# A change to a kernel

A Trainium2 kernel in Tile. Each change is traced through the code before it is run; then its result is given, and at the end why.

## The inputs

From the reference program:

~~~python
D_MODEL = 1024
BATCH = 1
SEQ = 256
DEPTH = 2
GRID_W = 64
CTX_LEN = 256
N_MIXERS = 2
N_A_LAYERS = (DEPTH + 1) // 2
N_B_LAYERS = DEPTH // 2
D_FF = 2816
N_MOD = 9
EPS = 1e-6
ROPE_BASE = 10000.0
Q_BLOCK = 128
NEG_INF = -1e30
A_HEADS = 8
A_HEAD_DIM = 64
A_V_DIM = 2 * A_HEAD_DIM
A_QKV_COLS = 3 * A_HEADS * A_V_DIM
A_WIDTH = A_HEADS * A_V_DIM
B_Q_HEADS = 16
B_KV_HEADS = 4
B_HEAD_DIM = 64
B_GROUP = B_Q_HEADS // B_KV_HEADS
B_QKV_COLS = (B_Q_HEADS + 2 * B_KV_HEADS) * B_HEAD_DIM
B_WIDTH = B_Q_HEADS * B_HEAD_DIM
WINDOW = 128
BAND_BLOCK = 128
N_BRANCH = 4
A_HEADS_2 = 4
A_HEAD_DIM_2 = 128
A_WIDTH_2 = A_HEADS_2 * A_HEAD_DIM_2
IDX_HEADS = 4
IDX_DIM = 64
TOPK_MAX = 256
CB_WIDTH = 512
CB_CONV = 31
CC_WIDTH = 512
CC_CONV = 3
SB_HEADS = 4
SB_HEAD_DIM = 128
SB_WIDTH = SB_HEADS * SB_HEAD_DIM
FFN_CONV = 3
ROPE_THETA = 500000.0
ROT_FRACTION_DIV = 4
BLOCK_Q = 128
NORM_EPS = 1e-6
N_IN = sum(SPLIT_SIZES)
_drawn_inputs = setup_inputs
def setup_inputs(seed=0):
    out = dict(first_inputs(seed))
    for name, value in second_inputs(seed + 1).items():
        if name != "x":
            out[name + "_2"] = value
    return out
def setup_inputs(seed=0):
    import zlib
    import numpy as np
    out = dict(_drawn_inputs(seed))
    spreads = {}
    factors = {'b_q_gain': 6.836,
     'b_k_gain': 6.495,
     'b_sink': 8.0,
     'g_qa_2': 7.305,
     'g_ka_2': 6.951,
     'g_kidx_2': 3.006,
     'cb_conv_b_2': 2.858,
     'cb_ln_b_2': 5.791}
    for name, (base, spread) in spreads.items():
        noise = np.random.default_rng([zlib.crc32(name.encode()), seed]).standard_normal(out[name].shape)
        drawn = base * np.exp(spread * noise) if base else spread * noise
        out[name] = __import__('jax').numpy.asarray(drawn.astype(out[name].dtype))
    for name, factor in factors.items():
        out[name] = (out[name] * factor).astype(out[name].dtype)
    return out
~~~

## The kernel

This version passes the check below. Parts that the changes do not touch are left out, as marked.

~~~python
import math
from contextlib import ExitStack, contextmanager
import numpy as np
import concourse.bass as bass
import concourse.tile as tile
from concourse import mybir
from concourse._compat import with_exitstack
F32 = mybir.dt.float32
F32R = mybir.dt.float32r
I32 = mybir.dt.int32
AF = mybir.ActivationFunctionType
OP = mybir.AluOpType
AX = mybir.AxisListType
D = 1024
NC = 8
L = 256
DFF = 2816
NH = DFF // 128
EPS = 1e-6
NEG = -1e30
LAM_INIT = 0.8 - 0.6 * math.exp(-0.3 * 0)
W_IN_AQ, W_IN_AK, W_IN_AV = 0, 512, 1024
W_IN_IDX = 1536
W_IN_GA, W_IN_GB = 1860, 2372
W_IN_CB, W_IN_CC, W_IN_CX = 2884, 3396, 3908
W_IN_SQ, W_IN_SK, W_IN_SV = 4420, 4932, 5444
W_IN_GATE = 5956
ALL = [getattr(mybir.EngineType, e) for e in ("DVE", "Activation", "PE", "SP")]
# ... lines 29 to 33 left out
C_ID, C_COS, C_SIN, C_BAND, C_TRI, C_NEG, C_INV = 0, 128, 256, 384, 640, 768, 896
C_COLS = 896 + 24
def shape_constants():
# ... lines 37 to 57 left out
    return t
class Act:
    def __init__(s, room, n, T):
        s.per = 1024 // T
        m = (n + s.per - 1) // s.per
        s.hi = [room((128, s.per, T), F32R) for _ in range(m)]
        s.lo = [room((128, s.per, T), F32R) for _ in range(m)]
    def pair(s, k, sl=slice(None)):
        i, j = divmod(k, s.per)
        return s.hi[i][:, j, sl], s.lo[i][:, j, sl]
class Net:
    def __init__(s, ctx, tc, A, out):
        s.tc, s.nc, s.A, s.out = tc, tc.nc, A, out
        s.n = 0
        pool = lambda name, bufs, **k: ctx.enter_context(tc.tile_pool(name=name, bufs=bufs, **k))
        s.cp = pool("const", 1)
        s.rp = pool("raw", 3)
        s.wp = pool("wparts", 4)
        s.hp = pool("h", 8)
        s.tp = pool("tmp", 4)
        s.sp = pool("small", 8)
        s.mp = pool("misc", 2)
        s.pp = pool("psum", 4, space=bass.MemoryType.PSUM)
        s.late = ExitStack()
        s.cls = "m"
        s.turns = True
        s.bg, s.seen, s.turn, s.every = [], [None, None], 0, 1
    @contextmanager
    def side(s, cls):
        was, s.cls = s.cls, cls
        yield
        s.cls = was
    @contextmanager
    def phase(s, big, tp=1, ts=1, tu=1, **more):
        with s.tc.tile_pool(name=s.nm("phase"), bufs=1) as s.ph:
            s.bufs = dict(big=big, tp=tp, ts=ts, tu=tu, **more)
            yield
            assert not s.bg or all(c == "m" for _, c in s.bg)
    def nm(s, p):
        s.n += 1
        return f"{p}{s.n}"
    def const(s, shape, dt=F32, name="c"):
        n = s.nm(name)
        return s.cp.tile(shape, dt, name=n, tag=n)
    def room(s, tag):
        return lambda shape, dt=F32: s.ph.tile(list(shape), dt, name=s.nm(tag), tag=tag, bufs=s.bufs[tag])
    def big(s, shape, dt=F32):
        return s.room("big")(shape, dt)
    def tmp(s, shape=(128, 512), dt=F32):
        if s.cls == "m":
            return s.tp.tile(list(shape), dt, name=s.nm("tmp"), tag="tm")
        return s.room("t" + s.cls)(shape, dt)
    def small(s, shape, dt=F32):
        return s.sp.tile(list(shape), dt, name=s.nm("sm"), tag="s" + s.cls, bufs=8)
    def ps(s, shape=(128, 512), cls=None):
        cls = cls or s.cls
        return s.pp.tile(list(shape), F32, name=s.nm("ps"), tag="p" + cls, bufs=dict(m=3, p=1, s=2, u=2)[cls])
    def hact(s, n, T):
        return Act(lambda shape, dt: s.hp.tile(list(shape), dt, name=s.nm("h"), tag="h"), n, T)
    def act(s, n, T):
        return Act(s.big, n, T)
    def beside(s, gen, cls="s"):
        s.bg.append((gen, cls))
        return gen
    @contextmanager
    def behind(s, *engines):
        left, found = set(engines), []
        for ins in reversed(s.nc.cur_bb.bb.instructions):
            if not left:
                break
            if ins.engine in left:
                left.remove(ins.engine)
                found.append(ins)
        with ExitStack() as stack:
            for ins in found:
                stack.enter_context(s.tc.issue_after(ins))
            yield
    def pinned(s, gen, *engines):
        while True:
            with s.behind(*engines):
                if next(gen, s) is s:
                    return
            yield
    def step(s, i=0):
        gen, cls = s.bg.pop(i)
        with s.side(cls):
            if next(gen, s) is not s:
                s.bg.insert(len(s.bg) if s.turns else i, (gen, cls))
    def pause(s):
        for _ in range(4):
            yield
    def pump(s):
        s.turn += 1
        for mine in (False, True):
            at = [i for i, (_, cls) in enumerate(s.bg) if (cls == "p") == mine]
            if at and not (mine and s.turn % s.every):
                s.step(at[0])
    def finish(s, gen, until=lambda: False):
        while not until():
            at = [i for i, (g, _) in enumerate(s.bg) if g is gen]
            if not at:
                return
            s.step(at[0])
    def raw(s, src):
        shape = list(src.shape)
        t = s.rp.tile(shape, F32, name=s.nm("raw"), tag="raw")
        s.nc.sync.dma_start(t, src)
        return t
    def wparts(s, view):
        shape = list(view.shape)
        hi = s.wp.tile(shape, F32R, name=s.nm("whi"), tag="whi")
        lo = s.wp.tile(shape, F32R, name=s.nm("wlo"), tag="wlo")
        s.nc.scalar.activation(hi, view, AF.Copy)
        s.nc.vector.tensor_tensor(lo, view, hi.bitcast(F32), OP.subtract)
        return hi, lo
    def mm3(s, o, a, b, first, last):
        mm = s.nc.tensor.matmul
        mm(o, a[0], b[0], start=first, stop=False)
        mm(o, a[0], b[1], start=False, stop=False)
        mm(o, a[1], b[0], start=False, stop=last)
    def split_sb(s, dst, src):
        hi, lo = dst
        s.nc.scalar.activation(hi, src, AF.Copy)
        s.nc.vector.tensor_tensor(lo, src, hi.bitcast(F32), OP.subtract)
    def weights(s, w, row0, K, col0, ncols):
        step, pstep = 2048 // K, 1024 // K
        for c0 in range(0, ncols, step):
            n = min(step, ncols - c0)
            raw = s.raw(w[row0:row0 + 128 * K, col0 + c0:col0 + c0 + n].rearrange("(k p) n -> p k n", p=128))
            for p0 in range(0, n, pstep):
                yield (c0 + p0,) + s.wparts(raw[:, :, p0:min(p0 + pstep, n)])
    def lin_t(s, w, row0, K, col0, ncols, x, T, cb):
        for c0, hi, lo in s.weights(w, row0, K, col0, ncols):
            for j in range(hi.shape[2] // 128):
                o = s.ps((128, T))
                js = slice(j * 128, (j + 1) * 128)
                for k in range(K):
                    s.mm3(o, (hi[:, k, js], lo[:, k, js]), x.pair(k), k == 0, k == K - 1)
                cb(c0 // 128 + j, o)
                s.pump()
# ... lines 198 to 200 left out
        def run(i, st):
            if i == len(parts):
                parts.append(next(come))
            if i not in o:
                o[i] = s.ps((128, 2 * L))
            sl = slice(st * L, (st + 1) * L)
            _, hi, lo = parts[i]
            for k in range(NC):
                s.mm3(o[i][:, sl], (hi[:, k, :], lo[:, k, :]), x.pair(k, sl), k == 0, k == NC - 1)
            if not st:
                (on_u if i > 1 else on_g)(i % 2, o[i])
            s.pump()
# ... lines 213 to 219 left out
        pair = [lambda sl, a=a, k=k: a.pair(k, sl) for a, n in x for k in range(n)]
        gen = iter(())
# ... lines 222 to 237 left out
    def drain(s, gen):
        for _ in gen:
            pass
    def lin_n(s, x, groups, *jobs, between=()):
        parts, outs = [], []
        for w, col0, ncols, _ in jobs:
            kk = 2048 // ncols if ncols in (256, 512) else 4
            kp = kk // 2
            views = []
            for k0 in range(0, NC, kk):
                raw = s.raw(w[128 * k0:128 * (k0 + kk), col0:col0 + ncols].rearrange("(k p) n -> p k n", p=128))
                for kq in range(0, kk, kp):
                    views.append((k0 + kq, raw[:, kq:kq + kp, :]))
            parts.append(views)
            outs.append({})
        def run(i, g, ti, k0, hi, lo):
            if g not in outs[i]:
                outs[i][g] = s.ps((128, len(groups[g]), jobs[i][2]))
            mm, o, t = s.nc.tensor.matmul, outs[i][g][:, ti, :], groups[g][ti]
            for j in range(hi.shape[1]):
                k = k0 + j
                a = x.pair(k, slice(t * 128, (t + 1) * 128))
                mm(o, a[0], hi[:, j, :], start=k == 0, stop=False)
                mm(o, a[0], lo[:, j, :], start=False, stop=False)
                mm(o, a[1], hi[:, j, :], start=False, stop=k == NC - 1)
        def done(i):
            with s.side("p"):
                jobs[i][3]([outs[i][g] for g in range(len(groups))])
            for g in groups:
                for _ in g:
                    s.pump()
        if all(len(g) == 1 for g in groups):
            for i in range(len(jobs)):
                for k0, v in parts[i]:
                    hi, lo = s.wparts(v)
                    for g in range(len(groups)):
                        run(i, g, 0, k0, hi, lo)
                done(i)
            return
        ready = [[(k0,) + s.wparts(v) for k0, v in p] for p in parts]
        for g in range(len(groups)):
            if g == 1:
                s.drain(between)
            for i in range(len(jobs)):
                for ti in range(len(groups[g])):
                    for part in ready[i]:
                        run(i, g, ti, *part)
                if g == len(groups) - 1:
                    done(i)
    def rsqrt(s, m, n):
        v = s.nc.vector
        y, a = s.small((128, n)), s.small((128, n))
        yi = y.bitcast(I32)
        v.tensor_scalar(yi, m.bitcast(I32), 1, None, op0=OP.logical_shift_right)
        v.tensor_scalar(yi, yi, -1.0, float(0x5F3759DF), op0=OP.mult, op1=OP.add)
        for _ in range(3):
            v.tensor_tensor(a, y, y, OP.mult)
            v.scalar_tensor_tensor(a, a, -0.5, m, op0=OP.mult, op1=OP.mult)
            v.scalar_tensor_tensor(y, a, 1.5, y, op0=OP.add, op1=OP.mult)
        return y
    def mean_eps(s, src, n, scale=1.0):
        m = s.small((128, n))
        s.nc.vector.tensor_scalar(m, src, scale, EPS, op0=OP.mult, op1=OP.add)
        return m
    def col_sums(s, src, w, more=None):
        o = s.ps((128, 2, 2), "s")
        for t in range(2):
            sl = slice(t * 128, (t + 1) * 128)
            s.nc.tensor.matmul(o[:, t, :], src[:, sl], w, start=True, stop=more is None)
            if more is not None:
                s.nc.tensor.matmul(o[:, t, :], more[:, sl], w, start=False, stop=True)
        return o[:, :, 0]
    def row_bcast(s, y):
        o = s.ps((128, L), "s")
        for t in range(2):
            s.nc.tensor.transpose(o[:, t * 128:(t + 1) * 128], y[:, t:t + 1].to_broadcast([128, 128]), s.ident)
        return o
    def square_sums(s, src, n, w):
        acc = s.mp.tile([128, L], F32, name=s.nm("acc"), tag="acc")
        for c in range(n - 1):
            q = acc if c == 0 else s.tmp((128, L))
            s.nc.scalar.activation(q, src(c), AF.Square)
            if c:
                s.nc.vector.tensor_tensor(acc, acc, q, OP.add)
        q = s.tmp((128, L))
        s.nc.scalar.activation(q, src(n - 1), AF.Square)
        return s.col_sums(acc, w, q)
    def watch(s, st):
        s.seen[st] = []
    def see(s, st, c):
        if s.seen[st] is None:
            return
        first = not s.seen[st]
        q = s.mp.tile([128, L], F32, name=s.nm("acc"), tag="acc") if first else s.tmp((128, L))
        s.nc.scalar.activation(q, s.X[st][:, c, :], AF.Square)
        if len(s.seen[st]) == 2:
            acc, last = s.seen[st]
            s.nc.vector.tensor_tensor(acc, acc, last, OP.add)
            s.seen[st].pop()
        s.seen[st].append(q)
    def x_rstd(s, st):
        if s.seen[st] is None:
            s.watch(st)
            for c in range(NC):
                s.see(st, c)
        sums = s.col_sums(s.seen[st][0], s.mean_d, s.seen[st][1])
        s.seen[st] = None
        return s.rsqrt(s.mean_eps(sums, 2), 2)
# ... lines 346 to 360 left out
    def norm_begun(s, *a):
        gen = s.norm_mod(*a)
        next(gen)
        return gen
    def norm_gain(s, g):
        v = s.nc.vector
        raw, h = s.hact(NC, L), s.hact(NC, L)
# ... lines 368 to 373 left out
        r = s.mp.tile([128, 2], F32, name=s.nm("rstd"), tag="rstd")
        v.tensor_copy(r, y)
        rp = s.row_bcast(y)
        rb = s.mp.tile([128, L], F32, name=s.nm("rb"), tag="rb")
        s.nc.scalar.activation(rb, rp, AF.Copy)
        def scaled():
            for c in range(NC):
                t = s.tmp((128, L))
                v.scalar_tensor_tensor(t, s.X[0][:, c, :], g[:, c:c + 1], rb, op0=OP.mult, op1=OP.mult)
                s.split_sb(h.pair(c), t)
                yield
        return raw, r, rb, h, s.beside(scaled(), "m")
    def add_gated(s, l, j):
        def add(m, o, st):
            s.mod_ready(l, j)
            x = s.X[st][:, m, :]
            s.nc.vector.scalar_tensor_tensor(x, o, s.mods[l][:, j * 8 + m, st:st + 1], x, op0=OP.mult, op1=OP.add)
            s.see(st, m)
        return add
    def by_stream(s, T, add):
        def cb(m, o):
            for st in range(T // L):
                add(m, o[:, st * L:(st + 1) * L], st)
        return cb
    def add_plain(s, m, o, scale=1.0):
        x = s.X[0][:, m, :]
        s.nc.vector.scalar_tensor_tensor(x, o, scale, x, op0=OP.mult, op1=OP.add)
        s.see(0, m)
    def ffn(s, first, h, more, T, wg, gcol, wu, ucol, wo, pre, mul, cb, tail=None):
        groups = [[0, 1]] + [list(range(a, a + 4)) for a in range(2, NH, 4)]
        last = None
# ... lines 405 to 410 left out
                def on_g(j, o):
                    got[j] = pre(g[c0 + j], o, head)
                def on_u(j, o):
                    t = s.tmp((128, T))
                    mul(t, got[j], o, head)
                    s.split_sb(a.pair(c0 + j), t)
# ... lines 417 to 431 left out
    def silu_t(s, c, o, head):
        t = s.tmp((128, o.shape[1]))
        s.nc.scalar.activation(t, o, AF.Silu)
        return t
    def mul_t(s, dst, g, u, head):
        s.nc.vector.tensor_tensor(dst, g, u, OP.mult)
    def ffn_mod(s, h, ready, T, l, j, wi, wo, after=None):
        add = s.add_gated(l, j + 2)
        nxt = tail = None
        if after:
            nxt = s.hact(NC, T)
            tail = add, lambda: s.norm_mod(nxt, 1, *after)
        with s.phase(big=8):
            s.ffn(h, h, ready, T, wi, 0, wi, DFF, wo, s.silu_t, s.mul_t, s.by_stream(T, add), tail)
        return nxt, after and s.norm_begun(nxt, 0, *after)
    def load_rows(s, items):
        total = sum(a.shape[0] for _, a in items)
        store = s.const((128, total), name="cols")
        at = 0
# ... lines 451 to 466 left out
        at = 0
        for cur, n in batches:
            st = s.mp.tile([128, 128], F32, name=s.nm("rows"), tag="rows")
# ... lines 470 to 477 left out
    def bcast_rows(s, name, ap, n, t=None):
        if t is None:
            t = s.const((128, n), name=name)
        s.nc.sync.dma_start(t, bass.AP(tensor=ap.tensor, offset=ap.offset, ap=[[0, 128], [1, n]]))
        return t
    def setup(s):
        nc, A, v = s.nc, s.A, s.nc.vector
        s.col, s.half, s.gain, s.rope = {}, {}, {}, {}
        s.K = s.const((128, C_COLS), name="K")
        nc.sync.dma_start(s.K[:, C_ID:C_COS], A["consts"][:, C_ID:C_COS])
        s.ident = s.K[:, C_ID:C_ID + 128]
        xp = s.late.enter_context(s.tc.tile_pool(name="xctx", bufs=1))
        s.X = [s.const((128, NC, L), name="X"), xp.tile([128, NC, L], F32, name="Xc")]
# ... lines 491 to 499 left out
        for _ in rows:
# ... lines 501 to 508 left out
    def load_x(s):
        nc, A = s.nc, s.A
        for _ in range(2):
            next(s.ada_gen[0])
        tiles = []
        for st, name in ((1, "ctx"), (0, "x")):
            for t in range(2):
                raw = s.wp.tile([128, D], F32, name=s.nm("x"), tag="whi")
# ... lines 517 to 519 left out
        for _ in s.late_rows[0]:
            pass
        for st, raw in ((1, tiles[:2]), (0, tiles[2:])):
# ... lines 523 to 528 left out
    def store_x(s):
        nc = s.nc
        ot = [s.rp.tile([128, D], F32, name=s.nm("raw"), tag="raw") for _ in range(2)]
        for c in range(0, NC, 4):
            for t in range(2):
                o = s.ps((128, 4, 128))
                for cc in range(4):
                    nc.tensor.transpose(o[:, cc, :], s.X[0][:, c + cc, t * 128:(t + 1) * 128], s.ident)
                nc.vector.tensor_copy(ot[t][:, c * 128:(c + 4) * 128], o.rearrange("p c q -> p (c q)"))
                nc.sync.dma_start(s.out[0, t * 128:(t + 1) * 128, c * 128:(c + 4) * 128],
                                  ot[t][:, c * 128:(c + 4) * 128])
    def ada(s, l):
        nc, w = s.nc, s.A["ada_w"][l]
        mod, bias = s.mods[l], s.col[f"ada_b{l}"]
        for G in range(5):
            n = 2048 if G < 4 else 1024
            q = n // 4
            kk = 2048 // n
            o = s.ps((128, q))
            for k0 in range(0, NC, kk):
                raw = s.raw(w[128 * k0:128 * (k0 + kk), 2048 * G:2048 * G + n].rearrange("(k p) n -> p k n", p=128))
                for kj in range(kk):
                    k = k0 + kj
                    for j in range(4):
                        nc.tensor.matmul(o[32 * j:32 * j + 32, :], s.csil[:, k, :], raw[:, kj, j * q:(j + 1) * q],
                                         start=k == 0, stop=k == NC - 1)
                for _ in range(2 if G > 1 or l else 1):
                    yield
            t = s.tmp((128, q))
            nc.vector.tensor_copy(t, o)
            if G or l:
                yield
            nb = q // 128
            o2 = s.ps((128, nb, 128))
            for b in range(nb):
                nc.tensor.transpose(o2[:, b, :], t[:, b * 128:(b + 1) * 128], s.ident)
            nj = n // 128
            dst = mod[:, 16 * G:16 * G + nj, :].rearrange("p (j b) t -> p b j t", b=nb)
            b_ap = bias[:, 16 * G:16 * G + nj].rearrange("p (j b) -> p b j", b=nb)
            for st in range(2):
                nc.vector.tensor_tensor(dst[:, :, :, st], o2.rearrange("p b (j q) -> p b j q", q=32)[:, :, :, st],
                                        b_ap, OP.add)
            for jm in range(2 * G, min(2 * G + 2, 9)):
                mv = mod[:, 8 * jm:8 * jm + 8, :]
                if jm % 3 == 1:
# ... lines 574 to 578 left out
    def mod_ready(s, l, j):
        while s.ada_at[l] <= j // 2:
            with s.side("m"):
                next(s.ada_gen[l])
    def head_tables(s):
# ... lines 584 to 586 left out
        for m in "ab":
            for x in "qk":
                key = m + x
                g = s.bcast_rows("g" + key, A[f"{m}_{x}_gain"], 64)
                if x == "q":
                    v.tensor_scalar(g, g, 64 ** -0.5, None, op0=OP.mult)
                c = s.const((128, 2, 64), name="rc")
                sn = s.const((128, 2, 64), name="rs")
                v.tensor_tensor(c, cos, g[:, None, :].to_broadcast([128, 2, 64]), OP.mult)
                g3 = g.rearrange("p (a b n) -> p a b n", a=2, b=2)
                for t in range(2):
# ... lines 598 to 600 left out
                                           op0=OP.mult, op1=OP.mult)
                    v.tensor_tensor(d4[:, :, 1, :], s4[:, :, 1, :], g3[:, :, 0, :], OP.mult)
                s.rope[key] = (c, sn)
                s.gain[key] = g
                yield
        s.sink = s.bcast_rows("sink", A["b_sink"], 16)
        lv = s.bcast_rows("lam", A["a_lambda"], 256, s.mp.tile([128, 256], F32, name="lam", tag="rb"))
        pr = s.mp.tile([128, 2, 64], F32, name="lamp", tag="rows")
        l4 = lv.rearrange("p (a b n) -> p a b n", a=2, b=2)
        v.tensor_tensor(pr, l4[:, :, 0, :], l4[:, :, 1, :], OP.mult)
        e = s.const((128, 2), name="lame")
        v.tensor_reduce(e, pr, axis=AX.X, op=OP.add)
        nc.scalar.activation(e, e, AF.Exp)
        s.neg_lam = s.const((128, 1), name="nlam")
        v.scalar_tensor_tensor(s.neg_lam, e[:, 1:2], -LAM_INIT, e[:, 0:1], op0=OP.add, op1=OP.subtract)
        s.subln = s.const((128, 1), name="subln")
        v.tensor_scalar(s.subln, s.col["subln"], 1.0 - LAM_INIT, None, op0=OP.mult)
    def head_norm(s, banks, nh, dh, r=None):
        v = s.nc.vector
        n = len(banks) * nh
        ss = s.small((128, n))
        for i, b in enumerate(banks):
            q = s.tmp((128, nh, dh))
            s.nc.scalar.activation(q, b, AF.Square)
            v.tensor_reduce(ss[:, i * nh:(i + 1) * nh], q, axis=AX.X, op=OP.add)
        if r is None:
            y = s.rsqrt(s.mean_eps(ss, n, 1.0 / dh), n)
        else:
            r2, m = s.small((128, len(banks))), s.small((128, n))
            v.scalar_tensor_tensor(r2, r, 1.0 / dh, r, op0=OP.mult, op1=OP.mult)
            for i in range(len(banks)):
                sl = slice(i * nh, (i + 1) * nh)
                v.tensor_scalar(m[:, sl], ss[:, sl], r2[:, i:i + 1], EPS, op0=OP.mult, op1=OP.add)
            y = s.rsqrt(m, n)
# ... lines 635 to 638 left out
    def unload(s, bank):
        x = s.tmp((128, 2, 4, 64))
        s.nc.scalar.activation(x, bank.rearrange("p t (h d) -> p t h d", d=64), AF.Copy)
        return x
    def scale_heads(s, x, r):
        x = x.rearrange("p t h d -> p (t h) d")
        s.nc.vector.tensor_tensor(x, x, r[:, :, None].to_broadcast([128, 8, 64]), OP.mult)
    def rope_lat(s, x, key, out):
        v = s.nc.vector
        c, sn = s.rope[key]
        u = s.tmp((128, 2, 4, 64))
        for t in range(2):
# ... lines 651 to 657 left out
            v.tensor_tensor(out(t), u[:, t], x[:, t], OP.add)
    def gain_ctx(s, x, key, out):
        for t in range(2):
            s.nc.vector.tensor_tensor(out(t), x[:, t], s.gain[key][:, None, :].to_broadcast([128, 4, 64]), OP.mult)
    def mixer_a(s, h, ready, after):
        nc, A, v = s.nc, s.A, s.nc.vector
        w, wo = A["a_w_qkv"][0], A["a_w_o"][0]
        add = s.add_gated(0, 5)
        G = [[2, 3], [0, 1]]
        gens = []
        def done(pr):
            for gen in gens[pr][:2]:
                s.finish(gen)
            return gens[pr][2]
        def out(pr):
            oact = done(pr)
            s.lin_t(wo, 256 * pr, 2, 0, D, oact, 512, s.by_stream(512, add))
# ... lines 675 to 696 left out
            def on_v(outs):
                for i, st in enumerate((1, 0)):
                    nc.scalar.activation(vt[:, 2 * st:2 * st + 2, :], outs[i], AF.Copy)
# ... lines 700 to 708 left out
        for gen, g in zip(gens[3], got):
            s.finish(gen, lambda: g)
        nxt = s.hact(NC, 512)
        def mid():
            gen = s.beside(s.norm_mod(nxt, 1, *after), "m")
            done(3)
            s.finish(gen)
            return iter(())
        s.lin_split(wo, 256 * 3, 2, [(gens[3][2], 2)], add, mid)
        return nxt, s.norm_begun(nxt, 0, *after)
    def attend_a(s, hh, qt, kt, vt, oact, got):
        nc, v = s.nc, s.nc.vector
        hi, lo = oact.pair(hh)
        for st, nk, kb in ((1, 256, L), (0, 512, 0)):
            os = s.room("o" + s.cls)((128, 2, 128))
            for qi in (2 * st, 2 * st + 1):
                mx, sm, f = s.small((128, 2)), s.small((128, 2)), s.small((128, 2))
                S = [s.ps() for _ in range(2)]
                if st:
                    pb = s.tmp((128, 2, 256))
                    P = [pb[:, c, :] for c in range(2)]
                else:
                    P = [s.tmp() for _ in range(2)]
# ... lines 732 to 745 left out
                for j in range(nk // 128):
                    nc.tensor.transpose(pt[:, j * 128:(j + 1) * 128], a[:, j * 128:(j + 1) * 128], s.ident)
                at = s.tmp((128, nk))
                nc.scalar.activation(at, pt, AF.Copy)
                for j in range(nk // 128):
                    nc.tensor.matmul(po, at[:, j * 128:(j + 1) * 128], vt[:, kb // 128 + j, hh * 128:(hh + 1) * 128],
                                     start=j == 0, stop=j == nk // 128 - 1)
                nc.scalar.activation(os[:, qi - 2 * st, :], po, AF.Copy, scale=f[:, 0:1])
                yield
            q = s.tmp((128, 2, 128))
            nc.scalar.activation(q, os, AF.Square)
            ss = s.small((128, 2))
            v.tensor_reduce(ss, q, axis=AX.X, op=OP.add)
            y = s.rsqrt(s.mean_eps(ss, 2, 1.0 / 128), 2)
            v.tensor_tensor(q, os, y[:, :, None].to_broadcast([128, 2, 128]), OP.mult)
            pt = s.ps((128, 256))
            for qi in range(2):
                nc.tensor.transpose(pt[:, qi * 128:(qi + 1) * 128], q[:, qi, :], s.ident)
            sl = slice(st * L, (st + 1) * L)
            nc.scalar.activation(hi[:, sl], pt, AF.Copy, scale=s.subln)
            v.scalar_tensor_tensor(lo[:, sl], pt, s.subln, hi[:, sl].bitcast(F32), op0=OP.mult, op1=OP.subtract)
            got.append(st)
            yield
    def mixer_b(s, h, ready):
        nc, A, v = s.nc, s.A, s.nc.vector
        w, wo = A["b_w_qkv"][0], A["b_w_o"][0]
        G = [[2, 3], [0, 1]]
        kz = [[s.big((128, 2, 512)) for _ in range(2)] for _ in range(2)]
        for i in range(2):
            nc.gpsimd.memset(kz[0][i][64:128], 0.0)
            nc.gpsimd.memset(kz[1][i][0:64], 0.0)
        vt = s.big((128, 4, 256))
        def on_k(outs):
            xs = [s.unload(o) for o in outs]
            rs = s.head_norm([y.rearrange("p t h d -> p (t h) d") for y in xs], 8, 64)
            for i, st in enumerate((1, 0)):
                kd = [s.tmp((128, 4, 2, 64)) for _ in range(2)]
                s.scale_heads(xs[i], rs[i])
                (s.gain_ctx if st else s.rope_lat)(xs[i], "bk", lambda t: kd[t][:, :, 0, :])
                for t in range(2):
                    nc.scalar.activation(kd[t][:, :, 1, :], kd[t][:, :, 0, :], AF.Copy)
                    o = s.ps((128, 4, 128))
                    for g in range(4):
                        nc.tensor.transpose(o[:, g, :], kd[t][:, g].rearrange("p u d -> p (u d)"), s.ident)
                    sl = slice(st * L + t * 128, st * L + (t + 1) * 128)
                    for i2 in range(2):
                        nc.scalar.activation(kz[0][i2][0:64, :, sl], o[0:64, 2 * i2:2 * i2 + 2, :], AF.Copy)
                        nc.vector.tensor_copy(kz[1][i2][64:128, :, sl], o[64:128, 2 * i2:2 * i2 + 2, :])
        def on_v(outs):
            for i, st in enumerate((1, 0)):
                nc.scalar.activation(vt[:, 2 * st:2 * st + 2, :], outs[i], AF.Copy)
        s.lin_n(h, G, (w, D, 256, on_k), (w, D + 256, 256, on_v), between=ready)
        oact = s.act(8, L)
        gens = []
        for g in range(4):
            got = {}
            def on_q(outs):
                x = s.unload(outs[0])
                s.scale_heads(x, s.head_norm([x.rearrange("p t h d -> p (t h) d")], 8, 64)[0])
                s.rope_lat(x, "bq", lambda t: x[:, t])
                o = s.ps((128, 2, 2, 128))
                for cc in range(2):
                    for t in range(2):
                        nc.tensor.transpose(o[:, cc, t, :],
                                            x[:, t, 2 * cc:2 * cc + 2, :].rearrange("p h d -> p (h d)"), s.ident)
                qt = s.room("qt")((128, 2, 256))
                nc.scalar.activation(qt, o.rearrange("p c t q -> p c (t q)"), AF.Copy)
                got["q"] = qt
            for gen in gens[g - 2] if g > 1 else ():
                s.finish(gen)
            s.lin_n(h, [[0, 1]], (w, 256 * g, 256, on_q))
            gens.append([s.beside(s.attend_b(g, cc, got["q"], kz, vt, oact), "su"[cc]) for cc in range(2)])
        while s.bg:
            s.pump()
        s.watch(0)
        s.lin_t(wo, 0, NC, 0, D, oact, L, s.by_stream(L, s.add_gated(1, 5)))
    def attend_b(s, g, cc, qt, kz, vt, oact):
        nc, v = s.nc, s.nc.vector
        for hf in range(2):
            hd = 4 * g + 2 * cc + hf
            at = s.room("at")((128, 4, 256))
            banks = [s.ps() for _ in range(2)]
            for qi in range(2):
                sc = banks[qi]
                nc.tensor.matmul(sc, qt[:, cc, qi * 128:(qi + 1) * 128], kz[hf][g // 2][:, g % 2, :],
                                 start=True, stop=True)
                far = sc[:, 128 * (1 - qi):128 * (2 - qi)]
                v.tensor_tensor(far, far, s.K[:, C_BAND + 128 * qi:C_BAND + 128 * (qi + 1)], OP.add)
                m, sm = s.small((128, 2)), s.small((128, 2))
                v.tensor_reduce(m[:, 0:1], sc, axis=AX.X, op=OP.max)
                v.tensor_scalar(m[:, 1:2], m[:, 0:1], s.sink[:, hd:hd + 1], -1.0, op0=OP.max, op1=OP.mult)
                p = s.tmp()
                nc.scalar.activation(p, sc, AF.Exp, bias=m[:, 1:2], accum_out=sm[:, 0:1])
                nc.scalar.activation(sm[:, 1:2], s.sink[:, hd:hd + 1], AF.Exp, bias=m[:, 1:2])
                v.tensor_tensor(sm[:, 0:1], sm[:, 0:1], sm[:, 1:2], OP.add)
                v.reciprocal(sm[:, 1:2], sm[:, 0:1])
                if hf:
                    nc.scalar.activation(p, p, AF.Copy, scale=sm[:, 1:2])
                else:
                    v.tensor_scalar(p, p, sm[:, 1:2], None, op0=OP.mult)
                for j in range(4):
                    nc.tensor.transpose(sc[:, j * 128:(j + 1) * 128], p[:, j * 128:(j + 1) * 128], s.ident)
                nc.scalar.activation(at[:, :, qi * 128:(qi + 1) * 128], sc.rearrange("p (j q) -> p j q", j=4), AF.Copy)
                yield
            hs = slice(64 * hf, 64 * hf + 64)
            po = banks[0][hs, 0:256]
            for j in range(4):
                nc.tensor.matmul(po, vt[:, j, g * 64:(g + 1) * 64], at[:, j, :], start=j == 0, stop=j == 3)
            hi, lo = oact.pair(2 * g + cc)
            s.split_sb((hi[hs], lo[hs]), po)
            yield
    def setup2(s):
        nc, A, v = s.nc, s.A, s.nc.vector
        r = lambda ap: ap.rearrange("(n p) -> n p", p=128)
        r2 = lambda ap: ap.rearrange("j (n p) -> (j n) p", p=128)
        for l in range(2):
            yield from s.load_rows([(f"{k}{l}", r(A[k + "_2"][l])) for k in
                                    ("g_mix", "g_ffn", "cb_conv_b", "cb_ln_g", "cb_ln_b", "b_gate")]
                                   + [(f"{k}{l}", r2(A[k + "_2"][l])) for k in
                                      ("cc_conv_w", "cb_conv_w", "ffn_conv_w")])
            for k in (f"b_gate{l}", f"cb_conv_w{l}"):
                v.tensor_scalar(s.col[k], s.col[k], 0.5, None, op0=OP.mult)
                s.half[k] = s.col[k]
            yield
        for l in range(2):
            for k, n in (("g_qa", 128), ("g_ka", 128), ("g_kidx", 64)):
                s.gain[f"{k}{l}"] = s.bcast_rows(f"{k}{l}", A[k + "_2"][l], n)
            g = s.gain[f"g_qa{l}"]
            v.tensor_scalar(g, g, 128 ** -0.5, None, op0=OP.mult)
        yield
        s.rope2_tables()
    def conv_rooms(s):
        s.late.close()
        up = s.late.enter_context(s.tc.tile_pool(name="conv", bufs=1))
        s.U = up.tile([128, 4, 30 + L], F32, name="U")
        s.U2 = up.tile([128, 4, 2 + L], F32, name="U2")
        s.nc.gpsimd.memset(s.U[:, :, 0:30], 0.0)
        s.nc.gpsimd.memset(s.U2[:, :, 0:2], 0.0)
    def rope2_tables(s):
# ... lines 885 to 932 left out
    def dsa(s, l, x0, r):
        nc, v, w = s.nc, s.nc.vector, s.A["w_in_2"][l]
        G = [[0], [1]]
        got = {}
        def on_idx(outs):
            x = s.big((128, 2, 6, 64))
            wi = s.mp.tile([128, 2, 4], F32, name=s.nm("wi"), tag="wi")
# ... lines 940 to 980 left out
        def on_v(outs):
            vt = s.big((128, 2, 512))
            for t in range(2):
                nc.scalar.activation(vt[:, t, :], outs[t][:, 0, :], AF.Copy, scale=r[:, t:t + 1])
            got["v"] = vt
# ... lines 986 to 989 left out
    def attend_dsa(s, got):
        nc, v = s.nc, s.nc.vector
        qt, kt, vt = got["q"], got["k"], got["v"]
# ... lines 993 to 995 left out
        oact = got["o"] = s.act(4, L)
        for t in range(2):
# ... lines 998 to 1031 left out
            yield
    def select_mask(s, t, qi, ki, wi, masks):
        nc, v = s.nc, s.nc.vector
        nk = 128 * (t + 1)
# ... lines 1036 to 1065 left out
        def on_b(m, o):
            sg[m] = s.tmp((128, L))
            nc.scalar.activation(sg[m], o, AF.Tanh, scale=0.5)
        def on_a(m, o):
            v.scalar_tensor_tensor(s.U[:, m, 30:30 + L], sg[m], 1.0, o, op0=OP.add, op1=OP.mult)
# ... lines 1071 to 1073 left out
        got = {}
# ... lines 1075 to 1077 left out
        taps, bias = s.half[f"cb_conv_w{l}"], s.col[f"cb_conv_b{l}"]
# ... lines 1079 to 1098 left out
        oact = got["o"] = s.act(4, L)
# ... lines 1100 to 1113 left out
        oact = s.act(4, L)
        gc, cv = {}, {}
        def on_c(m, o):
            gc[m] = s.tmp((128, L))
            nc.scalar.activation(gc[m], o, AF.Copy)
        def on_x(m, o):
            v.tensor_tensor(s.U2[:, m, 2:2 + L], o, gc[m], OP.mult)
            t = cv[m] = s.tmp((128, L))
            v.tensor_scalar(t, s.U2[:, m, 0:L], taps[:, m:m + 1], None, op0=OP.mult)
            for j in (1, 2):
                v.scalar_tensor_tensor(t, s.U2[:, m, j:j + L], taps[:, 4 * j + m:4 * j + m + 1], t,
                                       op0=OP.mult, op1=OP.add)
        def on_b(m, o):
            v.tensor_tensor(cv[m], o, cv[m], OP.mult)
            s.split_sb(oact.pair(m), cv[m])
# ... lines 1129 to 1132 left out
    def stick(s, l, x0, r, h):
        nc, v, w = s.nc, s.nc.vector, s.A["w_in_2"][l]
        qs, ks = (s.hp.tile([128, 4, L], F32, name=s.nm("h"), tag="h") for _ in range(2))
        vs = s.big((128, 2, 512))
        def on_v(outs):
            for t in range(2):
                nc.scalar.activation(vs[:, t, :], outs[t][:, 0, :], AF.Copy, scale=r[:, t:t + 1])
# ... lines 1140 to 1143 left out
        got = {}
        gen = s.attend_stick(qs, ks, vs, got)
# ... lines 1146 to 1149 left out
        oact = got["o"] = s.act(4, L)
# ... lines 1151 to 1190 left out
        bias = s.half[f"b_gate{l}"]
        for half in range(2):
            sg = {}
            def on_g(m, o):
                sg[m] = s.tmp((128, L))
                i = 8 * b + 4 * half + m
                nc.scalar.activation(sg[m], o, AF.Tanh, scale=0.5, bias=bias[:, i:i + 1])
            def on_y(m, o):
                dst = merged[0][half][:, m, :]
                g = dst if b == 2 else sg[m]
                v.scalar_tensor_tensor(g, sg[m], 1.0, o, op0=OP.add, op1=OP.mult)
                if b == 2:
                    return
                v.tensor_tensor(dst, dst, sg[m], OP.add)
                if merged[1]:
                    s.split_sb(merged[1].pair(4 * half + m), dst)
# ... lines 1207 to 1226 left out
        def mul(dst, g, u, head):
            v.tensor_tensor(dst, g, u, OP.mult)
            if head:
                v.tensor_tensor(dst, dst, rb, OP.mult)
        return pre, mul
    def layer2(s, l):
        A = s.A
        x0, r, _, h, more = s.norm_gain(s.col[f"g_mix{l}"])
        with s.phase(big=12, tp=2, ts=3, tu=3, msk=2, qi=2):
            ga, oa = s.dsa(l, x0, r)
            stick = s.stick(l, x0, r, h)
            next(stick)
            s.finish(more)
            gb, ob = s.conv_b(l, h)
            gd, od = next(stick)
            merged = [[s.hp.tile([128, 4, L], F32, name=s.nm("h"), tag="h") for _ in range(2)], None]
            s.branch(l, 2, h, A["w_oc_2"][l], None, dict(o=s.conv_c(l, h)), merged)
            s.branch(l, 0, h, A["w_oa_2"][l], ga, oa, merged)
            s.branch(l, 3, h, A["w_od_2"][l], gd, od, merged)
            merged[1] = s.act(NC, L)
            s.branch(l, 1, h, A["w_ob_2"][l], gb, ob, merged)
            s.watch(0)
            s.lin_t(A["w_merge_2"][l], 0, NC, 0, D, merged[1], L, lambda m, o: s.add_plain(m, o, 0.5))
            x0, _, rb, h, more = s.norm_gain(s.col[f"g_ffn{l}"])
        with s.phase(big=8, gp=3):
            s.ffn(x0, h, more, L, A["w_ffn_gate_2"][l], 0, A["w_ffn_up_2"][l], 0, A["w_ffn_down_2"][l],
                  *s.conv_pre(l, rb), s.add_plain)
    def run(s):
        A = s.A
# ... lines 1256 to 1259 left out
        for _ in range(3):
            next(s.ada_gen[0])
        ready = [s.norm_begun(h, st, 0, 0) for st in (0, 1)]
        s.mod_ready(0, 1)
        s.beside(s.ada_gen[0], "m")
        tables = s.beside(s.pinned(s.head_tables(), *ALL), "m")
        more = s.beside(s.pinned(s.late_rows[1], *ALL), "m")
        h, lat = s.ffn_mod(h, ready, 512, 0, 0, A["ffn_pre_wi"][0], A["ffn_pre_wo"][0], (0, 3))
        s.finish(more)
        s.finish(tables)
        s.finish(s.ada_gen[0])
        yield "pre0"
        s.beside(s.ada_gen[1], "m")
        with s.phase(big=6, tp=4, ts=3, tu=3, oa=4, os=2, ou=2):
            h, lat = s.mixer_a(h, lat, (0, 6))
        yield "mixa"
        h, lat = s.ffn_mod(h, (lat, ()), 512, 0, 6, A["ffn_post_wi"][0], A["ffn_post_wo"][0], (1, 0))
        yield "post0"
        more = s.beside(s.pinned(s.setup2(), *ALL), "m")
        h, lat = s.ffn_mod(h, (lat, ()), 512, 1, 0, A["ffn_pre_wi"][1], A["ffn_pre_wo"][1], (1, 3))
        s.finish(more)
        s.finish(s.ada_gen[1])
        yield "pre1"
        with s.phase(big=9, tp=5, ts=2, tu=2, qt=2, at=3):
            s.mixer_b(h, lat)
        yield "mixb"
        h = s.hact(NC, L)
        s.drain(s.norm_mod(h, 0, 1, 6))
        s.ffn_mod(h, None, L, 1, 6, A["ffn_post_wi"][1], A["ffn_post_wo"][1])
        yield "post1"
        s.conv_rooms()
        s.turns = False
        s.layer2(0)
        yield "l20"
        s.layer2(1)
        yield "l21"
@with_exitstack
def tile_kernel(ctx: ExitStack, tc: tile.TileContext, A: dict, out: bass.AP):
    net = Net(ctx, tc, A, out)
    for _ in net.run():
        pass
    net.store_x()
    net.late.close()
_INS = ['x', 'c', 'ctx', 'c_ctx', 'ada_w', 'ada_b', 'ffn_pre_wi', 'ffn_pre_wo', 'ffn_post_wi', 'ffn_post_wo',
# ... lines 1304 to 1307 left out
def kernel(**inputs):
    import concourse.bacc as _bacc
    from concourse.bass_utils import run_bass_kernel_spmd as _run
    nc = _bacc.Bacc("TRN2", target_bir_lowering=False, num_devices=1)
    arrays, A = {}, {}
    given = {name: np.ascontiguousarray(inputs[name]) for name in _INS}
    given["consts"] = shape_constants()
    for name, a in given.items():
        arrays[f"in_{name}_dram"] = a
        A[name] = nc.dram_tensor(f"in_{name}_dram", a.shape, mybir.dt.from_np(a.dtype), kind="ExternalInput").ap()
    out = nc.dram_tensor("out_0_dram", (1, L, D), F32, kind="ExternalOutput").ap()
# ... lines 1319 to 1323 left out
~~~

## The check

Each version is built for the chip and then run in the instruction-level simulator with its race detector on. The run must end, and the outputs must be finite and agree with the reference within bounds. A version can fail by a data race, a semaphore race, a deadlock, NaN or inf, wrong values, a read of memory that it has not written, or a refusal by the build. The simulator fills memory that was never written with NaN and refuses most reads of bytes that still belong to an earlier tile. Tile gives a tile its slot at its first write; tiles of one tag take their slots in the order in which the code first writes them, while other ready work may be reordered; a deadlock over slots is found when the kernel is built. The race detector takes semaphore waits and drains, with what follows from them, as order. Queue order serves between TensorE's matmuls and transposes, except in the row-tile case below; on another engine it does not order a compute instruction's write after an earlier compute instruction's read, whatever the distance. It also counts as data races, when nothing orders them, two engines on one PSUM bank and 32-partition quadrant, reads included; two matmuls from different row tiles of one tiling mode into one bank and quadrant; and two Pool instructions in which different Q7 cores both read or both write the same 16 partitions, the cores being counted from each operand's start partition. A wait on an engine's compute instruction covers its earlier compute instructions. Most reads of SBUF or PSUM bytes last written under another tensor's name are refused, padding included.

## Change 1, to the kernel above

~~~diff
--- before.py
+++ after.py
@@ -8,6 +8,7 @@
 F32 = mybir.dt.float32
 F32R = mybir.dt.float32r
 I32 = mybir.dt.int32
+BF16 = mybir.dt.bfloat16
 AF = mybir.ActivationFunctionType
 OP = mybir.AluOpType
 AX = mybir.AxisListType
@@ -80,7 +81,7 @@
         s.pp = pool("psum", 4, space=bass.MemoryType.PSUM)
         s.late = ExitStack()
         s.cls = "m"
-        s.turns = True
+        s.turns, s.went = "each", {}
         s.bg, s.seen, s.turn, s.every = [], [None, None], 0, 1
     @contextmanager
     def side(s, cls):
@@ -142,16 +143,21 @@
         gen, cls = s.bg.pop(i)
         with s.side(cls):
             if next(gen, s) is not s:
-                s.bg.insert(len(s.bg) if s.turns else i, (gen, cls))
+                s.bg.insert(len(s.bg) if s.turns == "each" else i, (gen, cls))
     def pause(s):
         for _ in range(4):
             yield
     def pump(s):
         s.turn += 1
         for mine in (False, True):
-            at = [i for i, (_, cls) in enumerate(s.bg) if (cls == "p") == mine]
-            if at and not (mine and s.turn % s.every):
-                s.step(at[0])
+            first = {}
+            for i, (_, cls) in enumerate(s.bg):
+                if (cls == "p") == mine:
+                    first.setdefault(cls if s.turns == "class" else mine, i)
+            if first and not (mine and s.turn % s.every):
+                cls = min(first, key=lambda c: s.went.get(c, 0))
+                s.went[cls] = s.turn
+                s.step(first[cls])
     def finish(s, gen, until=lambda: False):
         while not until():
             at = [i for i, (g, _) in enumerate(s.bg) if g is gen]
@@ -552,7 +558,7 @@
                     for j in range(4):
                         nc.tensor.matmul(o[32 * j:32 * j + 32, :], s.csil[:, k, :], raw[:, kj, j * q:(j + 1) * q],
                                          start=k == 0, stop=k == NC - 1)
-                for _ in range(2 if G > 1 or l else 1):
+                for _ in range(2 if l else 2 if G > 1 else 1):
                     yield
             t = s.tmp((128, q))
             nc.vector.tensor_copy(t, o)
@@ -604,6 +610,11 @@
                 s.gain[key] = g
                 yield
         s.sink = s.bcast_rows("sink", A["b_sink"], 16)
+        s.neg_sink = s.const((128, 16), name="nsink")
+        v.tensor_scalar(s.neg_sink, s.sink, -1.0, None, op0=OP.mult)
+        s.ident16, s.band16 = s.const((128, 128), BF16, name="id16"), s.const((128, 256), BF16, name="band16")
+        v.tensor_copy(s.ident16, s.ident)
+        v.tensor_copy(s.band16, s.K[:, C_BAND:C_BAND + 256])
         lv = s.bcast_rows("lam", A["a_lambda"], 256, s.mp.tile([128, 256], F32, name="lam", tag="rb"))
         pr = s.mp.tile([128, 2, 64], F32, name="lamp", tag="rows")
         l4 = lv.rearrange("p (a b n) -> p a b n", a=2, b=2)
@@ -770,10 +781,7 @@
         nc, A, v = s.nc, s.A, s.nc.vector
         w, wo = A["b_w_qkv"][0], A["b_w_o"][0]
         G = [[2, 3], [0, 1]]
-        kz = [[s.big((128, 2, 512)) for _ in range(2)] for _ in range(2)]
-        for i in range(2):
-            nc.gpsimd.memset(kz[0][i][64:128], 0.0)
-            nc.gpsimd.memset(kz[1][i][0:64], 0.0)
+        kt = [s.big((128, 2, 512)) for _ in range(2)]
         vt = s.big((128, 4, 256))
         def on_k(outs):
             xs = [s.unload(o) for o in outs]
@@ -789,14 +797,14 @@
                         nc.tensor.transpose(o[:, g, :], kd[t][:, g].rearrange("p u d -> p (u d)"), s.ident)
                     sl = slice(st * L + t * 128, st * L + (t + 1) * 128)
                     for i2 in range(2):
-                        nc.scalar.activation(kz[0][i2][0:64, :, sl], o[0:64, 2 * i2:2 * i2 + 2, :], AF.Copy)
-                        nc.vector.tensor_copy(kz[1][i2][64:128, :, sl], o[64:128, 2 * i2:2 * i2 + 2, :])
+                        nc.scalar.activation(kt[i2][:, :, sl], o[:, 2 * i2:2 * i2 + 2, :], AF.Copy)
         def on_v(outs):
             for i, st in enumerate((1, 0)):
                 nc.scalar.activation(vt[:, 2 * st:2 * st + 2, :], outs[i], AF.Copy)
         s.lin_n(h, G, (w, D, 256, on_k), (w, D + 256, 256, on_v), between=ready)
         oact = s.act(8, L)
         gens = []
+        s.turns = "class"
         for g in range(4):
             got = {}
             def on_q(outs):
@@ -814,46 +822,55 @@
             for gen in gens[g - 2] if g > 1 else ():
                 s.finish(gen)
             s.lin_n(h, [[0, 1]], (w, 256 * g, 256, on_q))
-            gens.append([s.beside(s.attend_b(g, cc, got["q"], kz, vt, oact), "su"[cc]) for cc in range(2)])
+            gens.append([s.beside(s.attend_b(g, cc, got["q"], kt, vt, oact), "su"[cc]) for cc in range(2)])
         while s.bg:
             s.pump()
         s.watch(0)
         s.lin_t(wo, 0, NC, 0, D, oact, L, s.by_stream(L, s.add_gated(1, 5)))
-    def attend_b(s, g, cc, qt, kz, vt, oact):
+    def attend_b(s, g, cc, qt, kt, vt, oact):
         nc, v = s.nc, s.nc.vector
-        for hf in range(2):
-            hd = 4 * g + 2 * cc + hf
-            at = s.room("at")((128, 4, 256))
-            banks = [s.ps() for _ in range(2)]
-            for qi in range(2):
-                sc = banks[qi]
-                nc.tensor.matmul(sc, qt[:, cc, qi * 128:(qi + 1) * 128], kz[hf][g // 2][:, g % 2, :],
-                                 start=True, stop=True)
-                far = sc[:, 128 * (1 - qi):128 * (2 - qi)]
-                v.tensor_tensor(far, far, s.K[:, C_BAND + 128 * qi:C_BAND + 128 * (qi + 1)], OP.add)
-                m, sm = s.small((128, 2)), s.small((128, 2))
-                v.tensor_reduce(m[:, 0:1], sc, axis=AX.X, op=OP.max)
-                v.tensor_scalar(m[:, 1:2], m[:, 0:1], s.sink[:, hd:hd + 1], -1.0, op0=OP.max, op1=OP.mult)
-                p = s.tmp()
-                nc.scalar.activation(p, sc, AF.Exp, bias=m[:, 1:2], accum_out=sm[:, 0:1])
-                nc.scalar.activation(sm[:, 1:2], s.sink[:, hd:hd + 1], AF.Exp, bias=m[:, 1:2])
-                v.tensor_tensor(sm[:, 0:1], sm[:, 0:1], sm[:, 1:2], OP.add)
-                v.reciprocal(sm[:, 1:2], sm[:, 0:1])
+        h0 = 4 * g + 2 * cc
+        os = s.room("o" + s.cls)((128, 2, 2, 64))
+        for qi in range(2):
+            S = [s.ps() for _ in range(2)]
+            P = [s.tmp() for _ in range(2)]
+            m, sm, f = s.small((128, 2)), s.small((128, 4)), s.small((128, 2))
+            for hf in range(2):
+                hs = slice(64 * hf, 64 * hf + 64)
+                nc.tensor.matmul(S[hf], qt[hs, cc, qi * 128:(qi + 1) * 128], kt[g // 2][hs, g % 2, :],
+                                 start=True, stop=False)
+            for hf in range(2):
+                nc.tensor.matmul(S[hf][:, 128 * (1 - qi):128 * (2 - qi)], s.ident16,
+                                 s.band16[:, 128 * qi:128 * (qi + 1)], start=False, stop=True)
+            for hf in range(2):
+                v.tensor_reduce(m[:, hf:hf + 1], S[hf], axis=AX.X, op=OP.max, negate=True)
+                v.tensor_tensor(m[:, hf:hf + 1], m[:, hf:hf + 1], s.neg_sink[:, h0 + hf:h0 + hf + 1],
+                                OP.min)
+                nc.scalar.activation(P[hf], S[hf], AF.Exp, bias=m[:, hf:hf + 1], accum_out=sm[:, hf:hf + 1])
+            v.tensor_tensor(sm[:, 2:4], s.sink[:, h0:h0 + 2], m, OP.add)
+            nc.scalar.activation(sm[:, 2:4], sm[:, 2:4], AF.Exp)
+            yield
+            v.tensor_tensor(f, sm[:, 0:2], sm[:, 2:4], OP.add)
+            v.reciprocal(f, f)
+            for hf in range(2):
+                for j in range(4):
+                    nc.tensor.transpose(S[hf][:, j * 128:(j + 1) * 128], P[hf][:, j * 128:(j + 1) * 128], s.ident)
                 if hf:
-                    nc.scalar.activation(p, p, AF.Copy, scale=sm[:, 1:2])
+                    v.tensor_copy(P[hf], S[hf])
                 else:
-                    v.tensor_scalar(p, p, sm[:, 1:2], None, op0=OP.mult)
+                    nc.scalar.activation(P[hf], S[hf], AF.Copy)
+            for hf in range(2):
+                po = S[hf][:, 0:64]
                 for j in range(4):
-                    nc.tensor.transpose(sc[:, j * 128:(j + 1) * 128], p[:, j * 128:(j + 1) * 128], s.ident)
-                nc.scalar.activation(at[:, :, qi * 128:(qi + 1) * 128], sc.rearrange("p (j q) -> p j q", j=4), AF.Copy)
-                yield
-            hs = slice(64 * hf, 64 * hf + 64)
-            po = banks[0][hs, 0:256]
-            for j in range(4):
-                nc.tensor.matmul(po, vt[:, j, g * 64:(g + 1) * 64], at[:, j, :], start=j == 0, stop=j == 3)
-            hi, lo = oact.pair(2 * g + cc)
-            s.split_sb((hi[hs], lo[hs]), po)
+                    nc.tensor.matmul(po, P[hf][:, j * 128:(j + 1) * 128], vt[:, j, g * 64:(g + 1) * 64],
+                                     start=j == 0, stop=j == 3)
+                nc.scalar.activation(os[:, qi, hf], po, AF.Copy, scale=f[:, hf:hf + 1])
             yield
+        po = s.ps((128, 256))
+        for qi in range(2):
+            nc.tensor.transpose(po[:, qi * 128:(qi + 1) * 128], os[:, qi].rearrange("p h d -> p (h d)"), s.ident)
+        s.split_sb(oact.pair(2 * g + cc), po)
+        yield
     def setup2(s):
         nc, A, v = s.nc, s.A, s.nc.vector
         r = lambda ap: ap.rearrange("(n p) -> n p", p=128)
@@ -1280,7 +1297,7 @@
         s.finish(more)
         s.finish(s.ada_gen[1])
         yield "pre1"
-        with s.phase(big=9, tp=5, ts=2, tu=2, qt=2, at=3):
+        with s.phase(big=7, tp=5, ts=4, tu=4, qt=2, os=2, ou=2):
             s.mixer_b(h, lat)
         yield "mixb"
         h = s.hact(NC, L)
@@ -1288,7 +1305,7 @@
         s.ffn_mod(h, None, L, 1, 6, A["ffn_post_wi"][1], A["ffn_post_wo"][1])
         yield "post1"
         s.conv_rooms()
-        s.turns = False
+        s.turns = None
         s.layer2(0)
         yield "l20"
         s.layer2(1)
~~~

### Trace

1. Hunks in order.
 - `BF16` is a new dtype name.
 - `s.turns` becomes `"each"`, with a new dict `s.went`.
 - `step` re-inserts at the end only for `"each"`.
 - `pump` picks, under `"class"`, the first generator of each class, least recently served.
 - `ada`: the yield count is rewritten.
 - `head_tables`: new constants `neg_sink` (128,16), `ident16` (128,128) and `band16` (128,256).
 - `mixer_b`: `kz` (4 tiles plus memsets) becomes `kt` (2 tiles); `s.turns = "class"`.
 - `attend_b` is rewritten: tags ps/pu, ts/tu, os/ou, ss/su.
 - The phase becomes `big=7, ts=4, tu=4, os=2, ou=2`, and `at` goes.
 - `s.turns = None` before `layer2`.

2. Scheduler. With `"each"` the dict `first` has the single key `mine`, holding the first index, and `s.step(first[cls])` is the old `s.step(at[0])`. With `None` re-insertion is at `i`, as `False` gave. `2 if l else 2 if G > 1 else 1` gives l=0,G=0: 1; G=2: 2; l=1: 2, which is unchanged. These close by equality.

3. Can two generators of one class interleave and starve the two banks of `ps`? At g=0 gens[0] are appended. At g=1 `lin_n` pumps gens[0], then gens[1] are appended. At g=2 gens[0] are finished before any pump, and `lin_n` then steps gens[1]. At g=3 gens[1] are finished first. In `while s.bg: s.pump()` the list is 2s,2u,3s,3u; `setdefault` takes 2s and 2u, and `s.bg.insert(... else i ...)` puts each back where it was, so 3s starts only after 2s has ended. Within a class the generators are serial.

4. PSUM slots. Tag `ps` has 2 bufs, `pu` 2, `m` 3 and `p` 1, so 8 banks. One generator takes S0,S1 (qi=0), S0,S1 (qi=1), then `po`. S0 is first written by the first matmul and S1 by the next, in code order. For qi=1, S0 waits for the `os` activation of qi=0, which needs only matmuls and an `f` already written in program order. `po` waits for the last read of a qi=1 bank. `col_sums` and `row_bcast` name class "s", but the printed `mixer_b` reaches them only from `ready`, drained in `lin_n` before attention, or from `add_gated`, after the pump loop. No cycle over slots appears.

5. Other slots. `ts`: P0,P1 per qi, 4 bufs, so two trips fit. Small tag: m, sm, f are first written in that order, 3 per qi, with 8 slots. `os`: one per generator, 2 slots, first written by the activation of qi=0, hf=0, on its own tag. `room("o" + s.cls)` finds `os` and `ou` in the phase. `big`: kt 2 + vt 1 + `act(8, L)` (per=4, so 2 hi + 2 lo) = 7, which equals `big=7`. Removed `at` (3 of 4 KiB) and two big tiles outweigh the added 2+2 tmp tiles of 2 KiB and four `os`/`ou` tiles of 1 KiB. The constants add 64+256+512 bytes for good; the totals of the other phases cannot be formed from the printed lines.

6. Score matmul. `qt[hs, cc, ...]` is (64,128) and `kt[g // 2][hs, g % 2, :]` is (64,512). For hf=1 both operands start at partition 64. The Trainium skill's tensor-engine page has the row tile follow the operands' SBUF start, at 0/32/64/96, so this is legal. Output 128×512 fp32 is one bank. Contents: `kd` holds k at u=0 and a copy at u=1, so after the transpose both halves of `o` hold head k; the single copy `o[:, 2 * i2:2 * i2 + 2, :]` fills all 128 rows of `kt`. Columns are written for st=0,1 and t=0,1, so all 512 are covered, and no memset is needed. qt rows 0-63 are head h0 and rows 64-127 head h0+1.

7. Do row tiles collide in a bank? hf=0 (rows 0-63) writes S0 and hf=1 (rows 64-127) writes S1, in different banks. Then `s.ident16` against `band16`, K=128, adds into both. Into S1 come a 64-row tile at row 64 and then the full array. The check's clause names different row tiles "of one tiling mode"; the full array is another mode, and its rows include the earlier tile's rows. Across generators 5 tiles rotate 2 slots, so S0 may take a bank S1 had; but in between stand the reads by ACT and DVE, which the new tile's first write waits for. That closes the reuse, and leaves the mode change as a small doubt.

8. Accumulation. The first matmul has `start=True` over the whole 512 columns, setting every bit. The Trainium skill's PSUM page says that a matmul without `first_mm` adds where the bit is set, so the 128 far columns receive score + band. Near columns end without `stop=True`; the same page has `last_mm` without effect on hardware. bf16 operands are paired with each other, and PSUM stays fp32. The ident row picks one band entry per output; the other products are 0 times a finite number, so no NaN. -1e30 fits the bf16 exponent range.

9. Who writes the new constants? `v.tensor_copy(s.band16, s.K[:, C_BAND:C_BAND + 256])` runs in `head_tables`, earlier than the old band read. The load of that part of `K` is in a left-out line, so its place is not shown; `s.ident` is loaded in the printed `setup`. `s.sink` is broadcast just above. `s.finish(tables)` precedes `mixer_b`, so all are written before use.

10. Softmax. `m = min(-max, -sink)` is -max(max, sink), provided `negate=True` negates the result. The exp uses `bias=m` and `accum_out=sm[:, hf]`; sm[:,2:4] = exp(sink + m). f = 1/(sum + sink term). All four columns of `sm` are written before they are read. The DVE reduce and the ACT exp read the same bank, but the exp waits for `m`, which the reduce feeds, so they do not overlap. One PSUM input per DVE instruction holds throughout.

11. Second half. The transposes overwrite S[hf] after the exp and reduce have read it; P[hf] is overwritten by `tensor_copy` (hf=1) or ACT (hf=0) after the transposes have read it, by Tile's tracking. `po = S[hf][:, 0:64]` is written after that copy has read the bank. lhsT is P^T (keys, 128 queries), rhs `vt[:, j, g*64:...]`, result (queries, 64). Key blocks agree: kt column 128j matches vt index j = 2*st+t. Scaling by f per query row falls on the partition axis of `os`, as required.

12. Finish. `os[:, qi]` as (128, h d) transposes to rows 64*hf+d, so `oact.pair(2 * g + cc)` gets heads 4g+2cc and +1 in the old layout. `split_sb` reads `po` on ACT, then on DVE, which needs `hi`, so the two reads are ordered. `qt` has 2 slots, and gens[g-2] are finished before on_q writes the third.

13. After `mixer_b`, `turns` stays `"class"` through post1. `while s.bg` leaves the list empty and `ready` is None, so nothing printed competes there; `run` then sets `None` before `layer2`.

14. Weighing. Nothing certain to fail was found. The riskiest new access is the full-array accumulate into S1 after the row tile at 64; the check's "one tiling mode" wording and the overlapping rows close it. Remaining doubts are the constants' space in unseen phases and the unseen `K` load. The forecast is a pass.

Verdict before the run: it passes the check (chance of passing: 80 in 100).

### Result

The version passed the check.

## Why change 1 passed

A near version deadlocked:

~~~text
DeadlockException: Deadlock detected!
Tile whi2277_13958 (needed by I-13960, InstActivation from kernel.py::171) is waiting for a slot of tag 'whi' of pool 'wparts' (bufs=4); all of that tag's slots are held by whi2259_13824, whi2263_13856, whi2268_13890, whi2272_13923.
Tile raw2323_14221 (needed by I-14222, InstDMACopy from kernel.py::165) is waiting for a slot of tag 'raw' of pool 'raw' (bufs=3); all of that tag's slots are held by raw2276_13956, raw2285_14024, raw2314_14157.
Tile ps2226_13594 (needed by I-13601, InstMatmult from kernel.py::834) is waiting for a slot of tag 'ps' of pool 'psum' (bufs=2); all of that tag's slots are held by ps2211_13555, ps2212_13556.
[cut]
~~~

From that version to this one:

~~~diff
--- before.py
+++ after.py
@@ -82,5 +82,5 @@
         s.late = ExitStack()
         s.cls = "m"
-        s.turns = True
+        s.turns, s.went = "each", {}
         s.bg, s.seen, s.turn, s.every = [], [None, None], 0, 1
     @contextmanager
@@ -144,5 +144,5 @@
         with s.side(cls):
             if next(gen, s) is not s:
-                s.bg.insert(len(s.bg) if s.turns else i, (gen, cls))
+                s.bg.insert(len(s.bg) if s.turns == "each" else i, (gen, cls))
     def pause(s):
         for _ in range(4):
@@ -151,7 +151,12 @@
         s.turn += 1
         for mine in (False, True):
-            at = [i for i, (_, cls) in enumerate(s.bg) if (cls == "p") == mine]
-            if at and not (mine and s.turn % s.every):
-                s.step(at[0])
+            first = {}
+            for i, (_, cls) in enumerate(s.bg):
+                if (cls == "p") == mine:
+                    first.setdefault(cls if s.turns == "class" else mine, i)
+            if first and not (mine and s.turn % s.every):
+                cls = min(first, key=lambda c: s.went.get(c, 0))
+                s.went[cls] = s.turn
+                s.step(first[cls])
     def finish(s, gen, until=lambda: False):
         while not until():
@@ -554,5 +559,5 @@
                         nc.tensor.matmul(o[32 * j:32 * j + 32, :], s.csil[:, k, :], raw[:, kj, j * q:(j + 1) * q],
                                          start=k == 0, stop=k == NC - 1)
-                for _ in range(2 if G > 1 or l else 1):
+                for _ in range(2 if l else 2 if G > 1 else 1):
                     yield
             t = s.tmp((128, q))
@@ -800,4 +805,5 @@
         oact = s.act(8, L)
         gens = []
+        s.turns = "class"
         for g in range(4):
             got = {}
@@ -1300,5 +1306,5 @@
         yield "post1"
         s.conv_rooms()
-        s.turns = False
+        s.turns = None
         s.layer2(0)
         yield "l20"
~~~

The place most likely to break was tag `ps`, with two slots. The rewritten `attend_b` holds both S banks over its first `yield`; the last read, `nc.scalar.activation(os[:, qi, hf], po, AF.Copy, scale=f[:, hf:hf + 1])`, comes in the next step. The earlier `attend_b` held at most one bank over a yield.

In the near version `s.turns` stayed True, so the closing `while s.bg` loop rotated 2s, 2u, 3s, 3u. The `s.nm` counter fits the message. A first part draws eight names for a new generator (os, two S, two P, three small). With 3s's banks as ps2211 and ps2212, its names end at 2217, 3u takes 2218 to 2225, and 2s's second trip begins at ps2226, the tile that waits.

The named wait is for banks still held by 3s. Likely the cycle closes through the small tag: 3s frees its banks only after its `f` is written, `f` follows 2s's `m` in code order, and that `m` needs ps2226. The stalled `whi` and `raw` tiles are probably downstream.

`first.setdefault(cls if s.turns == "class" else mine, i)` with re-insertion at `i` finishes 2s before 3s begins. The rule, first writes of one tag in code order, is the check's; the message shows the blocked slots.

The trace in hindsight. The forecast was right. Step 3 decided it: within a class the generators are serial, so the two-slot tag never serves two of them at once; step 4 then closes the slots for one generator. It asked the very question that the near version fails, though it did not name `f` as the link that likely closes the cycle. No step that the verdict rests on is false. One clause of step 4 is wrong, without harm: it names `add_gated` as a way to `col_sums` and `row_bcast`, but the printed `add_gated` calls only `mod_ready` and `see`, and the printed lines of neither reach them. Steps 5, 9 and 13 rested partly on left-out lines: other phases' space, where the band part of `K` is loaded, and the bodies of `norm_mod` and `ffn`. The pass settles for the checker the constants' space, the `K` load, the meaning of `negate=True` and the full-array accumulate of step 7. On the chip that accumulate is not run.

To carry over. When a generator is changed to keep all slots of a tag over a yield, run the scheduler's order by hand and check that no second generator of that class writes a tile of the tag before the first one's releasing read is written in code.
